# A change to a kernel

A Trainium2 kernel in Tile. Each change is traced through the code before it is run; then its result is given, and at the end why.

## The inputs

From the reference program:

~~~python
D_MODEL = 1024
BATCH = 1
SEQ = 1024
DEPTH = 1
DEC_BATCH = 8
DEC_SEQ = 1
PAST_LEN = 4096
PAGE_SIZE = 128
ATT_HEADS = 8
ATT_KV_HEADS = 2
ATT_GROUP = ATT_HEADS // ATT_KV_HEADS
HEAD_DIM = 64
WINDOW = 128
ATT_BLOCK = WINDOW
ROPE_DIMS = HEAD_DIM // 4
ROPE_THETA = 500000.0
RET_HEADS = 4
RET_DK = 128
RET_DV = 128
RET_CHUNK = 128
RET_THETA = 10000.0
ATT_WIDTH = ATT_HEADS * HEAD_DIM
KV_WIDTH = ATT_KV_HEADS * HEAD_DIM
RET_QK_WIDTH = RET_HEADS * RET_DK
RET_WIDTH = RET_HEADS * RET_DV
MIX_WIDTH = ATT_WIDTH + RET_WIDTH
IN_SPLITS = (ATT_WIDTH, KV_WIDTH, KV_WIDTH, RET_QK_WIDTH, RET_QK_WIDTH, RET_WIDTH, RET_WIDTH)
IN_WIDTH = sum(IN_SPLITS)
D_FF = -(-8 * D_MODEL // (3 * 256)) * 256
DEEPNORM_ALPHA = (2 * DEPTH) ** 0.25
DEEPNORM_BETA = (8 * DEPTH) ** -0.25
LN_EPS = 1e-5
GN_EPS = 1e-6
kernel_name = 'hymba_swa_sink_retention_deepnorm_adaln_step'
_first_inputs = setup_inputs
_narrow_inputs = setup_inputs
~~~

The reference program's inputs, by name, type and shape:

~~~text
x_prompt: float32 [1, 1024, 1024]
x_sample: float32 [8, 1, 1024]
c_prompt: float32 [1, 1024]
c_sample: float32 [8, 1024]
cache_k: float32 [1, 8, 128, 2, 64]
cache_v: float32 [1, 8, 128, 2, 64]
state_ret: float32 [1, 8, 4, 128, 128]
w_ada_mix: float32 [1, 1024, 3072]
b_ada_mix: float32 [1, 3072]
w_in: float32 [1, 1024, 2816]
att_sinks: float32 [1, 8]
ret_gn_w: float32 [1, 512]
w_out: float32 [1, 1024, 1024]
ln1_w: float32 [1, 1024]
ln1_b: float32 [1, 1024]
w_ada_ffn: float32 [1, 1024, 3072]
b_ada_ffn: float32 [1, 3072]
w_up: float32 [1, 1024, 5632]
w_down: float32 [1, 2816, 1024]
ln2_w: float32 [1, 1024]
ln2_b: float32 [1, 1024]
~~~

## The kernel

This version passes the check below. Parts that the changes do not touch are left out, as marked.

~~~python
import math
from collections import deque
from contextlib import ExitStack
import numpy as np
import concourse.bass as bass
import concourse.tile as tile
from concourse import mybir
F32 = mybir.dt.float32
F32R = mybir.dt.float32r
AF = mybir.ActivationFunctionType
ALU = mybir.AluOpType
D = 1024
T = 1024
# ... lines 14 to 19 left out
GRP = 344
ALPHA = 2.0 ** 0.25
LN_EPS = 1e-5
GN_EPS = 1e-6
# ... lines 24 to 29 stand in the diff
    return lg.astype(np.float32).astype(np.float64)
def _angles(pos, half, theta):
    inv = (float(theta) ** (-np.arange(half, dtype=np.float32) / np.float32(half)).astype(np.float64)).astype(np.float32)
    ang = pos.astype(np.float32)[:, None] * inv[None, :]
    return np.cos(ang.astype(np.float64)), np.sin(ang.astype(np.float64))
_C = {}
def _consts():
    cols = []
    at = 0
# ... lines 39 to 55 left out
    kk = np.arange(256)
# ... lines 57 to 69 left out
    put("src", np.tile(c, (128, 1)))
# ... lines 71 to 79 left out
class Merge:
    def __init__(self):
        self.done = set()
        self.groups = []
        self.clock = 0.0
        self.ts = 0.0
    def add(self, gens, window=1):
        self.groups.append([deque(gens), [], window])
# ... lines 88 to 98 left out
    def step(self, force=False):
        while True:
# ... lines 101 to 109 left out
            g, st = best
            try:
                r = next(st[0])
            except StopIteration:
                g[1].remove(st)
                continue
            if r[0] == "need":
                if r[1] not in self.done:
# ... lines 118 to 124 stand in the diff
        tm = 0.0
        self.ts = 0.0
        for r in main:
            if isinstance(r, tuple):
                while r[1] not in self.done:
                    assert self.step(True), ("stuck", r, [(x[2]) for g in self.groups for x in g[1]])
                continue
            tm += r
            self.clock += r
            while self.ts < tm * ratio:
                if not self.step():
                    break
# ... lines 137 to 140 left out
def emit(ctx, tc, I, O):
    nc = tc.nc
    cp = ctx.enter_context(tc.tile_pool(name="cp", bufs=1))
    pp = ctx.enter_context(tc.tile_pool(name="pgs", bufs=1))
    psp = ctx.enter_context(tc.tile_pool(name="psp", bufs=1, space=bass.MemoryType.PSUM))
    drp = ctx.enter_context(tc.tile_pool(name="drp", bufs=1, space=bass.MemoryType.DRAM))
    V, A, G, PE, SP = nc.vector, nc.scalar, nc.gpsimd, nc.tensor, nc.sync
    def page(name, dt=F32):
        return pp.tile([128, PAGE], dt, name=name, tag="pg", bufs=N_PAGES)
    def bank(name):
        return psp.tile([128, 512], F32, name=name, tag="ps", bufs=8)
    def small(name, shape, bufs=1, dt=F32):
        return cp.tile(shape, dt, name=name, tag=name, bufs=bufs)
# ... lines 154 to 157 left out
    M = Merge()
    done = M.done
    cst_w = I["cst"].shape[1]
    cst = small("cst", [128, cst_w])
    def C(name):
        a, b = _C[name]
        return cst[:, a:b]
# ... lines 165 to 171 left out
    units = [("kvq", k) for k in range(8)]
    GA = ["rk", "rv", "rq", "rg"]
    GB = ["q", "kv"] + GA
    for half in range(2):
        for j in (GA, GB)[half]:
            units += [("in", half, j, u) for u in range(8 // GR[j][2])]
    for half in range(2):
        for cg in range(2):
# ... lines 180 to 186 left out
    for ch in chunks:
        for F in ch:
            units.append(("g", F))
            units.append(("u", F))
        for F in ch:
# ... lines 192 to 198 stand in the diff
            return I["w_in"][u[1] * 128:(u[1] + 1) * 128, 0:768], 768, None
        if u[0] == "in":
            c0, w, nk = GR[u[2]]
            return (I["w_in"][u[3] * nk * 128:(u[3] + 1) * nk * 128, c0:c0 + w].rearrange("(a p) c -> p a c", p=128),
                    1024, nk)
        if u[0] == "out":
            return (I["w_out"][u[3] * 256:(u[3] + 1) * 256, u[2] * 512:(u[2] + 1) * 512]
                    .rearrange("(a p) c -> p a c", p=128), 1024, 2)
        if u[0] in ("g", "u"):
            c0 = u[1] * 128 + (DFF if u[0] == "u" else 0)
            return I["w_up"][:, c0:c0 + 128].rearrange("(a p) c -> p a c", p=128), 1024, 8
        return I["w_down"][u[1] * 128:(u[1] + 1) * 128, :], 1024, None
    def w_load(i):
        while state["ld"] <= min(i, len(units) - 1):
            j = state["ld"]
            src, n, a = usrc(units[j])
            t = page(f"raw{j}")
            dst = t[:, 0:n]
            if a:
                dst = dst.rearrange("p (a c) -> p a c", a=a)
# ... lines 219 to 227 stand in the diff
            w_load(j)
            n = usrc(u)[1]
            src = raw_t[j]
            if u[0] == "dn":
                t = page(f"wg{j}")
# ... lines 233 to 250 stand in the diff
        raw_t.pop(i)
    cT = small("cT", [128, 8, 32])
    shT = small("shT", [128, 8, 9])
    sc1T = small("sc1T", [128, 8, 9])
    A2 = small("A2", [128, 8, 9])
    B2 = small("B2", [128, 8, 9])
    hTs = small("hTs", [128, 8, 32])
    mixTs = small("mixTs", [128, 8, 32])
    sinkb = small("sinkb", [128, 8])
    nsink = small("nsink", [128, 8])
    sink64 = small("sink64", [128, 2])
    gnwh = small("gnwh", [128, 512])
    ffs = small("ffs", [128, 8, 32])
    xT_raw = {}
    def load_x(half, k2):
        t = page(f"xp{half}_{k2}")
        SP.dma_start(out=t[:, 0:1024].rearrange("p (t c) -> p t c", t=4),
# ... lines 268 to 271 left out
    def prep_hT(half, k):
        xp = xT_raw[half, k // 2]
        b = bank("xtp")
        for t in range(4):
            c0 = t * 256 + (k % 2) * 128
            PE.transpose(b[:, t * 128:(t + 1) * 128], xp[:, c0:c0 + 128], ident)
        tmp = tmp512("httmp")
        V.tensor_scalar(tmp, b, sc1T[:, k, 0:1], shT[:, k, 0:1], op0=ALU.mult, op1=ALU.add)
        h = page(f"hT{half}_{k}", F32R)
        A.copy(out=h[:, 0:512], in_=tmp)
        V.tensor_sub(out=h[:, 512:1024], in0=tmp, in1=f(h[:, 0:512]))
        hT[half, k] = h
    zq, zkv, zqg = {}, {}, {}
# ... lines 285 to 306 left out
        for s, pg in ((0, adsh), (1, adsc)):
            A.copy(out=pg[0:127, k * 128:(k + 1) * 128], in_=b[0:127, s * 128:(s + 1) * 128])
        for s, pg in ((0, adsh), (1, adsc)):
            PE.matmul(b[:, 256 + 9 * s:265 + 9 * s], lhsT=pg[:, k * 128:(k + 1) * 128], rhs=C("sel9"),
                      start=True, stop=True)
        V.tensor_copy(out=shT[:, k, :], in_=b[:, 256:265])
        V.tensor_scalar(sc1T[:, k, :], b[:, 265:274], 1.0, None, op0=ALU.add)
    def kvq_main(k, psq, pskv):
        h, l, raw = w_get(("kvq", k))
        x = hT[0, k]
        for t in range(4):
            xh, xl = x[:, t * 128:(t + 1) * 128], x[:, 512 + t * 128:640 + t * 128]
            mm3(psq[t], xh, xl, h[:, 0:512], l[:, 0:512], k == 0, k == 7)
            yield 648
# ... lines 321 to 326 stand in the diff
            zq[t] = z
            A.copy(out=z[:, 0:512], in_=psq[t])
        for t in range(4):
            V.tensor_copy(out=zq[t][:, 512:768], in_=pskv[t // 2][:, (t % 2) * 256:(t % 2) * 256 + 256])
    def samp_sum(dst, b, n):
        A.copy(out=dst, in_=b[0:8, 0:n])
        for g in range(1, 4):
            V.tensor_tensor(out=dst, in0=dst, in1=b[32 * g:32 * g + 8, 0:n], op=ALU.add)
    def start_phase():
        nonlocal adsh, adsc
        SP.dma_start(out=cst, in_=I["cst"])
        cin = page("cin")
        SP.dma_start(out=cin[0:1, 0:1024], in_=I["c_prompt"])
        SP.dma_start(out=cin[1:9, 0:1024], in_=I["c_sample"])
# ... lines 341 to 344 left out
        SP.dma_start(out=adsh[127:128, 0:1024], in_=I["b_ada_mix"][:, 0:1024])
        SP.dma_start(out=adsc[127:128, 0:1024], in_=I["b_ada_mix"][:, 1024:2048])
        ada_load0(1)
        w_load(1)
        V.memset(cT, 0.0)
        V.memset(hTs, 0.0)
        V.memset(mixTs, 0.0)
        V.memset(ffs, 0.0)
        th = page("cth")
        A.activation(out=th[0:9, 0:1024], in_=cin[0:9, 0:1024], func=AF.Tanh, scale=0.5)
        V.scalar_tensor_tensor(out=th[0:9, 0:1024], in0=th[0:9, 0:1024], scalar=1.0, in1=cin[0:9, 0:1024],
                               op0=ALU.add, op1=ALU.mult)
# ... lines 357 to 375 left out
        SP.dma_start(out=xs[0:8, 0:1024], in_=I["x_sample"])
# ... lines 377 to 379 left out
        V.tensor_tensor(out=hTs[:, :, 0:8], in0=b[:, 0:64].rearrange("p (a c) -> p a c", a=8), in1=sc1T[:, :, 1:9],
                        op=ALU.mult)
        V.tensor_tensor(out=hTs[:, :, 0:8], in0=hTs[:, :, 0:8], in1=shT[:, :, 1:9], op=ALU.add)
        kvq_evac(psq, pskv)
    def in_group(half, j, samples, prep=False):
# ... lines 385 to 394 left out
        for u in range(nu):
            h, l, raw = w_get(("in", half, j, u))
# ... lines 397 to 406 stand in the diff
                    first = k == 0 and (w == 512 or t % 2 == 0)
# ... lines 408 to 413 stand in the diff
                    k = k1 - 4 + q
                    PE.matmul(psz[32 * q:32 * q + 32, 0:w], lhsT=hTs[:, k, :],
# ... lines 416 to 450 left out
    MH, ML = {}, {}
    def mix_pages(half, j):
        if (half, j) not in MH:
# ... lines 454 to 460 left out
    def rope16(z, nh, cos, sin, R):
        zz = z[0:R, 0:nh * 64].rearrange("p (h d) -> p h d", d=64)
        t1 = small("rt1", [128, 10, 16])
        t2 = small("rt2", [128, 10, 16])
# ... lines 465 to 467 left out
        V.tensor_tensor(out=t1[0:R, 0:nh].rearrange("p h (s e) -> p h s e", s=2), in0=x4, in1=cb, op=ALU.mult)
        V.scalar_tensor_tensor(out=t2[0:R, 0:nh, 0:8], in0=zz[:, :, 8:16], scalar=-1.0, in1=sb, op0=ALU.mult,
                               op1=ALU.mult)
        V.tensor_tensor(out=t2[0:R, 0:nh, 8:16], in0=zz[:, :, 0:8], in1=sb, op=ALU.mult)
        V.tensor_tensor(out=zz[:, :, 0:16], in0=t1[0:R, 0:nh], in1=t2[0:R, 0:nh], op=ALU.add)
    def att_prep(b):
# ... lines 474 to 482 left out
        A.copy(out=q4[:, :, 0, :], in_=zqv)
        V.tensor_sub(out=q4[:, :, 1, :], in0=zqv, in1=f(q4[:, :, 0, :]))
        kd = tmp512("kd", F32R)
        k5 = kd.rearrange("p (a s r d) -> p a s r d", a=2, s=2, r=2)
# ... lines 487 to 493 stand in the diff
        for i in range(4):
# ... lines 495 to 498 left out
        A.copy(out=kview(kT[b])[:, :, 1, :], in_=bk3)
# ... lines 500 to 503 left out
        for i in range(2):
# ... lines 505 to 508 left out
            if i == 0:
                A.copy(out=qT[b][:, 0:512], in_=bq)
# ... lines 511 to 525 stand in the diff
            for i1 in range(2):
                i = 2 * i2 + i1
                h = 4 * u + i
                for s in range(2):
                    k0 = (u * 2 + s) * 256
                    PE.matmul(bk[:, i1 * 256:i1 * 256 + n], lhsT=qT[b][:, h * 128:(h + 1) * 128],
                              rhs=kv[:, k0 + off:k0 + 256], start=s == 0, stop=s == 1)
            for i1 in range(2):
                i = 2 * i2 + i1
                V.tensor_tensor_reduce(out=P[:, i * 256 + off:(i + 1) * 256], in0=bk[:, i1 * 256:i1 * 256 + n],
                                       in1=C("mask")[:, off:256], scale=1.0, scalar=NEG, op0=ALU.add, op1=ALU.max,
# ... lines 537 to 546 stand in the diff
            ap = P[:, i * 256 + off:(i + 1) * 256]
            V.tensor_scalar(ap, ap, den[:, i:i + 1], None, op0=ALU.mult)
    def att_T(b, u):
        P = Pt.pop((b, u))
        PT = page(f"PT{b}_{u}")
# ... lines 552 to 561 left out
    def att_PV(b, u):
# ... lines 563 to 571 left out
        half, tl = b // 4, b % 4
        mh, ml = mix_pages(half, u)
        src = bk[:, 0:256].rearrange("p (a c) -> p a c", a=2)
        oh = mh[:, 0:1024].rearrange("p (a c) -> p a c", a=2)[:, :, tl * 128:(tl + 1) * 128]
        ol = ml[:, 0:1024].rearrange("p (a c) -> p a c", a=2)[:, :, tl * 128:(tl + 1) * 128]
        A.copy(out=oh, in_=src)
        V.tensor_sub(out=ol, in0=src, in1=f(oh))
# ... lines 579 to 586 stand in the diff
        done.add(("pv", b, u))
        if b % 4 == 3 and u == 1:
            done.add(("att", b // 4))
# ... lines 590 to 597 left out
        M.add([att_unit(b, u) for b in bs for u in range(2)], 3)
        M.add([att_prep_n(b) for b in bs])
    tab_box = []
    Sst = [None]
    R = {}
    def ropefull(out, x, cos, sin, rows):
        xv = x.rearrange("p (h s d) -> p h s d", h=4, s=2)
        ov = out.rearrange("p (h s d) -> p h s d", h=4, s=2)
# ... lines 606 to 612 stand in the diff
    def bc4(ap, n):
        return ap.unsqueeze(2).to_broadcast([n, 4, 128])
    def h4(ap):
# ... lines 616 to 624 stand in the diff
        nm = small("gnm", [128, 4], 2)
        for h in range(4):
            V.bn_stats(st[0:rows, h], o[:, h * 128:(h + 1) * 128])
        for h in range(4):
            V.bn_aggr(mv[0:rows, h], st[0:rows, h])
        if scaled:
            V.tensor_tensor(out=rs[0:rows], in0=mv[0:rows, :, 1], in1=C("epg")[0:rows], op=ALU.add)
# ... lines 632 to 651 stand in the diff
    def ret_T(c):
# ... lines 653 to 664 left out
    def ret_S(c):
        qk = R[c]["qk"]
        sm = page(f"sm{c}")
# ... lines 668 to 671 left out
        V.tensor_tensor(out=h4(sm[:, 0:512]), in0=h4(b), in1=C("tri").unsqueeze(1).to_broadcast([128, 4, 128]),
                        op=ALU.mult)
        R[c]["sm"] = sm
    def ret_O(c):
        r = R[c]
        rr, vg, qk, sm = r["rr"], r["vg"], r["qk"], r["sm"]
        S = Sst[0]
        bs = bank("rst")
        for h in range(4):
            PE.matmul(bs[:, h * 128:(h + 1) * 128], lhsT=rr[:, 512 + h * 128:640 + h * 128],
                      rhs=vg[:, h * 128:(h + 1) * 128], start=True, stop=True)
        bo = bank("ro")
        for h in range(4):
            sl = slice(h * 128, (h + 1) * 128)
            PE.matmul(bo[:, sl], lhsT=sm[:, sl], rhs=vg[:, sl], start=True, stop=S is None)
            if S is not None:
                PE.matmul(bo[:, sl], lhsT=qk[:, sl], rhs=S[:, sl], start=False, stop=True)
        Sn = small("Sst", [128, 512], 2)
        src = bs
        if S is not None:
            V.tensor_tensor(out=Sn, in0=bs, in1=S, op=ALU.add)
            src = Sn
        V.tensor_tensor(out=h4(Sn), in0=h4(src), in1=bc4(C("g128"), 128), op=ALU.mult)
# ... lines 695 to 702 stand in the diff
        for h in range(4):
            PE.transpose(b[:, h * 128:(h + 1) * 128], sm[:, 512 + h * 128:640 + h * 128], ident)
        half, tl = c // 4, c % 4
        for j in range(2):
            mh, ml = mix_pages(half, 2 + j)
            src = b[:, j * 256:(j + 1) * 256].rearrange("p (a c) -> p a c", a=2)
            oh = mh[:, 0:1024].rearrange("p (a c) -> p a c", a=2)[:, :, tl * 128:(tl + 1) * 128]
            ol = ml[:, 0:1024].rearrange("p (a c) -> p a c", a=2)[:, :, tl * 128:(tl + 1) * 128]
            A.copy(out=oh, in_=src)
            V.tensor_sub(out=ol, in0=src, in1=f(oh))
    def ret_chunk(c):
# ... lines 714 to 730 stand in the diff
        yield 440, 0
    def add_retention(half):
        M.add([ret_chunk(4 * half + i) for i in range(4)], 2)
    gates = {}
    def ada_block(wname, bname, col, dst_page, dst0):
        b = bank("adab")
        for k2 in range(2):
# ... lines 738 to 745 left out
            for q in range(4):
                PE.matmul(b[32 * q:32 * q + 32, :], lhsT=cT[:, k2 * 4 + q, :],
                          rhs=rr[q // 2][:, (q % 2) * 512:(q % 2) * 512 + 512], start=k2 == 0, stop=k2 == 1)
            yield 880, 0
        A.copy(out=dst_page[0:127, dst0:dst0 + 512], in_=b[0:127, :])
    def ada_gate(which):
        wname, bname = ("w_ada_mix", "b_ada_mix") if which == 1 else ("w_ada_ffn", "b_ada_ffn")
        pg = page(f"adg{which}")
        SP.dma_start(out=pg[127:128, 0:1024], in_=I[bname][:, 2048:3072])
        for j in range(2):
            yield from ada_block(wname, bname, 2048 + 512 * j, pg, 512 * j)
        yield 0, 1000
        g = page(f"gate{which}")
        gates[which, "s"] = page("gates")
        for j in range(2):
            b = bank("gsel")
            PE.matmul(b, lhsT=C("selp"), rhs=pg[:, j * 512:(j + 1) * 512], start=True, stop=True)
            V.tensor_scalar(g[:, j * 512:(j + 1) * 512], b, 1.0, None, op0=ALU.add)
            yield 860, 0
            b = bank("gsels")
            PE.matmul(b[0:8, :], lhsT=C("sel9")[:, 1:9], rhs=pg[:, j * 512:(j + 1) * 512], start=True, stop=True)
            V.tensor_scalar(gates[which, "s"][0:8, j * 512:(j + 1) * 512], b[0:8, :], 1.0, None, op0=ALU.add)
            yield 860, 0
        gates[which] = g
        if which == 2:
            g2_box.append(g)
        done.add(f"g{which}")
    def ada_ffn_mod():
        rows = tmp512("lnrows")[:, 0:128]
        SP.dma_start(out=rows[0:8, :], in_=I["ln1_w"].rearrange("o (k p) -> (o k) p", p=128))
        SP.dma_start(out=rows[8:16, :], in_=I["ln1_b"].rearrange("o (k p) -> (o k) p", p=128))
        pgs = []
        for s in range(2):
            pg = page(f"adf{s}")
# ... lines 780 to 792 left out
        wb = small("lnwb", [128, 16])
        V.tensor_copy(out=wb, in_=b[:, 144:160])
        s1 = small("sc2", [128, 8, 9])
        V.tensor_scalar(s1, sc, 1.0, None, op0=ALU.add)
        V.tensor_tensor(out=A2, in0=s1, in1=wb[:, 0:8].unsqueeze(2).to_broadcast([128, 8, 9]), op=ALU.mult)
        V.tensor_tensor(out=B2, in0=s1, in1=wb[:, 8:16].unsqueeze(2).to_broadcast([128, 8, 9]), op=ALU.mult)
        V.tensor_tensor(out=B2, in0=B2, in1=sh, op=ALU.add)
        done.add("ab2")
        yield 500, 0
    def samp_ret():
        yield "need", ("zs", "rv")
        zkvs, zqgs = zs["r"][32:40], zs["r"][0:8]
        vd = drp.tile([8, 512], F32, name="vd")
        G.dma_start(out=vd, in_=zkvs[:, 512:1024])
# ... lines 807 to 814 left out
        ropefull(rr[0:8, 0:512], zqgs[:, 0:512], C("src")[0:8], C("srs")[0:8], 8)
        ropefull(rr[0:8, 512:1024], zkvs[:, 0:512], C("src")[32:40], C("srs")[32:40], 8)
        vb = []
        for i in range(4):
            t = page(f"vb{i}")
# ... lines 820 to 826 stand in the diff
        qs = small("qss", [128, 32])
        ks = small("kss", [128, 32])
        V.tensor_copy(out=qs.rearrange("p (b h) -> p h b", b=8), in_=b[:, 0:32].rearrange("p (h b) -> p h b", h=4))
# ... lines 830 to 832 left out
        bo = bank("sro")
        for i in range(4):
            st = state_pg[i]
            G.tensor_tensor(out=st[:, 0:1024].rearrange("p (b h e) -> p b h e", b=2, h=4),
                            in0=st[:, 0:1024].rearrange("p (b h e) -> p b h e", b=2, h=4),
                            in1=C("gam").unsqueeze(1).unsqueeze(3).to_broadcast([128, 2, 4, 128]), op=ALU.mult)
            for j in range(8):
                bh = 8 * i + j
# ... lines 841 to 866 stand in the diff
        V.tensor_copy(out=mixTs[:, 4:8, 0:8], in_=b[:, 0:32].rearrange("p (h b) -> p h b", h=4))
        done.add("mixs_r")
        yield 100, 0
    def samp_att():
        yield "need", ("zs", "q")
        yield "need", ("zs", "kv")
        z = zs["q"]
        SP.dma_start(out=O["nks"][:, 0:127, :], in_=I["cache_k"][:, 1:128, :])
        SP.dma_start(out=O["nvs"][:, 0:127, :], in_=I["cache_v"][:, 1:128, :])
        kc = page("kc")
        vc = page("vc")
        SP.dma_start(out=kc[:, 0:1024].rearrange("p (b d) -> p b d", b=8), in_=I["cache_k"].rearrange("b p d -> p b d"))
        SP.dma_start(out=vc[:, 0:1024].rearrange("p (b d) -> p b d", b=8), in_=I["cache_v"].rearrange("b p d -> p b d"))
        rope16(z, 10, C("sac")[0:8], C("sas")[0:8], 8)
        G.dma_start(out=O["nks"][:, 127, :], in_=z[0:8, 512:640])
        G.dma_start(out=O["nvs"][:, 127, :], in_=z[0:8, 640:768])
        qr = page("qr")
        V.tensor_copy(out=qr[0:8, 0:512].rearrange("p (i a d) -> p a i d", i=4, a=2),
                      in_=z[0:8, 0:512].rearrange("p (a i d) -> p a i d", a=2, i=4))
# ... lines 886 to 897 left out
        V.tensor_copy(out=kn, in_=b[:, 32:40])
# ... lines 899 to 911 left out
        V.tensor_copy(out=sT, in_=b[:, 0:64])
# ... lines 913 to 918 left out
        V.tensor_copy(out=P[:, 0:128], in_=b[0:64, 0:128])
        V.tensor_tensor(out=tmp8, in0=b[0:64, 128:136], in1=C("dg")[0:64], op=ALU.mult)
        V.tensor_reduce(out=P[:, 128:129], in_=tmp8, axis=mybir.AxisListType.X, op=ALU.add)
        mx = small("mxs", [64, 4])
        V.tensor_reduce(out=mx[:, 0:1], in_=P[:, 0:129], axis=mybir.AxisListType.X, op=ALU.max)
        V.scalar_tensor_tensor(out=mx[:, 0:1], in0=mx[:, 0:1], scalar=-0.125, in1=sink64[0:64, 1:2], op0=ALU.mult,
                               op1=ALU.min)
        V.tensor_tensor(out=mx[:, 1:2], in0=mx[:, 0:1], in1=sink64[0:64, 0:1], op=ALU.add)
        A.activation(out=P[:, 0:129], in_=P[:, 0:129], func=AF.Exp, bias=mx[:, 0:1], scale=0.125, accum_out=mx[:, 2:3])
        A.activation(out=mx[:, 1:2], in_=mx[:, 1:2], func=AF.Exp)
        V.tensor_tensor(out=mx[:, 2:3], in0=mx[:, 2:3], in1=mx[:, 1:2], op=ALU.add)
        V.reciprocal(out=mx[:, 2:3], in_=mx[:, 2:3])
# ... lines 931 to 937 left out
        V.tensor_copy(out=pT[:, 0:64], in_=b[:, 0:64])
        V.tensor_copy(out=pT[0:8, 64:128], in_=b[0:8, 64:128])
# ... lines 940 to 946 left out
        V.tensor_copy(out=oT, in_=b[:, 0:64])
        V.tensor_tensor(out=oT, in0=oT, in1=b[:, 64:128], op=ALU.add)
# ... lines 949 to 958 left out
    def out_proj(half, with_s):
        yield ("need", ("att", half))
        for cg in range(2):
# ... lines 962 to 964 left out
            for kp in range(4):
                if kp == 2:
                    yield ("need", ("ret", half))
                if cg == 0 and kp == 3:
                    for t in range(4):
                        x = page(f"xr{half}_{t}")
                        r0 = (half * 4 + t) * 128
                        SP.dma_start(out=x[:, 0:1024], in_=I["x"][r0:r0 + 128, :])
                        xr[half * 4 + t] = x
                    if with_s:
                        x = page("xrs")
# ... lines 976 to 981 stand in the diff
                    wh, wl = h[:, kk * 512:(kk + 1) * 512], l[:, kk * 512:(kk + 1) * 512]
                    for t in range(4):
# ... lines 984 to 989 stand in the diff
                        yield ("need", "mixs_r")
                        psz = bank("poutz")
                    for q in range(4):
                        w = (prev if q < 2 else raw)[:, (q % 2) * 512:(q % 2) * 512 + 512]
                        PE.matmul(psz[32 * q:32 * q + 32, :], lhsT=mixTs[:, 4 * (kp // 2) + q, :], rhs=w,
                                  start=kp == 1, stop=kp == 3)
                    yield 880
# ... lines 997 to 1002 stand in the diff
# ... lines 1003 to 1005 left out
            if with_s:
# ... lines 1007 to 1009 left out
# ... lines 1010 to 1018 stand in the diff
    ln1wb = []
    lnrs = {}
    def ln_stats(x, rows, key):
        st = small("lst", [128, 2, 6], 2)
# ... lines 1023 to 1028 left out
        G.tensor_tensor(out=rs[0:rows, 0:1], in0=rs[0:rows, 0:1], in1=C("mh")[0:rows, 0:1], op=ALU.pow)
        lnrs[key] = (mv, rs)
    def ln_norm(x, rows, key):
        mv, rs = lnrs.pop(key)
        V.scalar_tensor_tensor(out=rs[0:rows, 1:2], in0=mv[0:rows, 0:1], scalar=-1.0, in1=rs[0:rows, 0:1],
                               op0=ALU.mult, op1=ALU.mult)
# ... lines 1035 to 1044 stand in the diff
                H2H.append(page(f"h2h{k}", F32R))
# ... lines 1046 to 1068 left out
        V.tensor_tensor(out=tmp, in0=b[:, 0:64].rearrange("p (k r) -> p k r", k=8), in1=A2[:, :, 1:9], op=ALU.mult)
        V.tensor_tensor(out=tmp, in0=tmp, in1=B2[:, :, 1:9], op=ALU.add)
# ... lines 1071 to 1073 left out
    def ln1_load():
        for nm in ("ln1_w", "ln1_b"):
            t = page(nm + "b")
            SP.dma_start(out=t[:, 0:1024], in_=I[nm].to_broadcast([128, 1024]))
            ln1wb.append(t)
    def ln1_tile(t):
        yield "need", ("out", t // 4)
# ... lines 1081 to 1104 stand in the diff
        FH, FL = {}, {}
        last = len(chunks) - 1
        zsb = bank("zsb")
        ln2wb = []
        pend = []
        ch_of = {F: ch for ch in chunks for F in ch}
        def up(F, g):
# ... lines 1112 to 1131 left out
            A.activation(out=sg, in_=bs[0][:, 0:GRP], func=AF.Silu)
            ff = tmp512("ff")[:, 0:GRP]
# ... lines 1134 to 1141 stand in the diff
            if ci == 0:
                for g in range(3):
                    hi = min((g + 1) * GRP, T)
                    for t in range((hi + 127) // 128):
                        yield ("need", ("ln1", t))
                    if g == 2:
                        yield ("need", ("ln1", "s"))
                    for F in ch:
                        yield from up(F, g)
            else:
                for F in ch:
                    for g in range(3):
                        yield from up(F, g)
            for F in ch:
# ... lines 1156 to 1186 left out
            if ci < last:
                for hf in range(2):
                    for t in range(8):
                        yield from down(t, hf)
                samp()
                yield 880
            else:
# ... lines 1194 to 1200 stand in the diff
                            ks = slice(hf * 512, (hf + 1) * 512)
                            A.copy(out=tmp[0:8, ks], in_=zsb[64 * hf:64 * hf + 8, :])
# ... lines 1203 to 1206 left out
                        V.scalar_tensor_tensor(out=Z["s"][0:8, 0:1024], in0=Z["s"][0:8, 0:1024], scalar=ALPHA,
# ... lines 1208 to 1236 stand in the diff
            ln2_live.append([key, rows, dst, 0])
    def misc_loads():
        SP.dma_start(out=sinkb, in_=I["sinks"].to_broadcast([128, 8]))
# ... lines 1240 to 1248 left out
    with tc.manual_schedule():
# ... lines 1250 to 1255 left out
        def t1():
            for j in GA:
                if j == "rg":
                    load_x(1, 0)
# ... lines 1260 to 1281 stand in the diff
    "c_prompt": ("c_prompt", (1, D)), "c_sample": ("c_sample", (NS, D)),
    "cache_k": ("cache_k", (NS, 128, 128)), "cache_v": ("cache_v", (NS, 128, 128)),
    "state": ("state_ret", (NS * 4, 128, 128)),
# ... lines 1285 to 1298 left out
def kernel(**inputs):
# ... lines 1300 to 1302 left out
    arrays, I, O = {}, {}, {}
    for name, (src, shape) in _INS.items():
        a = np.ascontiguousarray(inputs[src]).reshape(shape)
        arrays["in_" + name] = a
        I[name] = nc.dram_tensor("in_" + name, shape, mybir.dt.from_np(a.dtype), kind="ExternalInput").ap()
    for name, a in zip(("cst", "tab"), _consts()):
        arrays["in_" + name] = a
        I[name] = nc.dram_tensor("in_" + name, a.shape, F32, kind="ExternalInput").ap()
    for name, (shape, _) in _OUTS.items():
        O[name] = nc.dram_tensor("out_" + name, shape, F32, kind="ExternalOutput").ap()
# ... lines 1313 to 1317 left out
~~~

## The check

Each version is built for the chip and then run in the instruction-level simulator with its race detector on. The run must end, and the outputs must be finite and agree with the reference within bounds. A version can fail by a data race, a semaphore race, a deadlock, NaN or inf, wrong values, a read of memory that it has not written, or a refusal by the build. The simulator fills memory that was never written with NaN and refuses most reads of bytes that still belong to an earlier tile. Tile gives a tile its slot at its first write; tiles of one tag take their slots in the order in which the code first writes them, while other ready work may be reordered; a deadlock over slots is found when the kernel is built. The race detector takes semaphore waits and drains, with what follows from them, as order. Queue order serves between TensorE's matmuls and transposes, except in the row-tile case below; on another engine it does not order a compute instruction's write after an earlier compute instruction's read, whatever the distance. It also counts as data races, when nothing orders them, two engines on one PSUM bank and 32-partition quadrant, reads included; two matmuls from different row tiles of one tiling mode into one bank and quadrant; and two Pool instructions in which different Q7 cores both read or both write the same 16 partitions, the cores being counted from each operand's start partition. A wait on an engine's compute instruction covers its earlier compute instructions. Most reads of SBUF or PSUM bytes last written under another tensor's name are refused, padding included.

## Change 1, to the kernel above

~~~diff
--- before.py
+++ after.py
@@ -24,6 +24,7 @@
 PAST = 4096
 NEG = -1e30
 N_PAGES = 45
+R1, R2, R3, R4, R5 = 1.0, 1.0, 1.2, 1.0, 1.0
 PAGE = NT
 def _gammas():
     lg = np.log1p(-np.exp(np.linspace(math.log(1.0 / 32), math.log(1.0 / 512), 4)))
@@ -118,7 +119,7 @@
                     st[2] = r[1]
                 continue
             self.clock = max(self.clock, st[1]) + r[0]
-            self.ts += r[0]
+            self.ts += max(r[0], 1.2 * r[2]) if len(r) > 2 else r[0]
             st[1] = self.clock + r[1]
             return True
     def run(self, main, ratio):
@@ -192,7 +193,7 @@
             units.append(("dn", F))
     uidx = {u: i for i, u in enumerate(units)}
     raw_t, split_t = {}, {}
-    state = {"ld": 0, "sp": 0}
+    state = {"ld": 0, "hi": 0, "lo": 0}
     g2_box = []
     def usrc(u):
         if u[0] == "kvq":
@@ -219,9 +220,9 @@
             SP.dma_start(out=dst, in_=src)
             raw_t[j] = t
             state["ld"] += 1
-    def w_split(i):
-        while state["sp"] <= min(i, len(units) - 1):
-            j = state["sp"]
+    def w_hi(i):
+        while state["hi"] <= min(i, len(units) - 1):
+            j = state["hi"]
             u = units[j]
             if u[0] == "dn" and "g2" not in done:
                 break
@@ -233,18 +234,32 @@
                 V.tensor_tensor(out=t[:, 0:n], in0=src[:, 0:n], in1=g2_box[0][:, 0:n], op=ALU.mult)
                 src = t
             h = page(f"wh{j}", F32R)
+            A.copy(out=h[:, 0:n], in_=src[:, 0:n])
+            split_t[j] = [h, None, src]
+            state["hi"] += 1
+    def w_lo(i):
+        while state["lo"] <= min(i, len(units) - 1):
+            j = state["lo"]
+            w_hi(j)
+            if state["hi"] <= j:
+                break
+            n = usrc(units[j])[1]
+            h, _, src = split_t[j]
             l = page(f"wl{j}", F32R)
-            A.copy(out=h[:, 0:n], in_=src[:, 0:n])
             V.tensor_sub(out=l[:, 0:n], in0=src[:, 0:n], in1=f(h[:, 0:n]))
-            split_t[j] = (h, l)
-            state["sp"] += 1
-    def w_get(u, la=2, sa=1):
+            split_t[j][1:] = [l, None]
+            state["lo"] += 1
+    depth = [2, 1, 0]
+    def w_get(u):
         i = uidx[u]
-        w_split(i)
-        w_load(i + la)
-        w_split(i + sa)
-        h, l = split_t[i]
+        w_lo(i)
+        w_load(i + depth[0])
+        w_hi(i + depth[1])
+        w_lo(i + depth[2])
+        h, l, _ = split_t[i]
         return h, l, raw_t[i]
+    def w_mid(u):
+        w_lo(uidx[u] + 1)
     def w_free(u):
         i = uidx[u]
         split_t.pop(i)
@@ -321,6 +336,8 @@
             mm3(pskv[t // 2][:, (t % 2) * 256:(t % 2) * 256 + 256], xh, xl, h[:, 512:768], l[:, 512:768],
                 k == 0 and t % 2 == 0, k == 7 and t % 2 == 1)
             yield 327
+            if t == 1:
+                w_mid(("kvq", k))
     def kvq_evac(psq, pskv):
         for t in range(4):
             z = page(f"zq0_{t}")
@@ -397,10 +414,10 @@
             raws.append(raw)
             for kk in range(nk):
                 k = nk * u + kk
-                if prep and k + 1 < 8:
+                if prep and k + 2 < 8:
                     if k % 2 == 0 and k + 4 < 8:
                         load_x(half, k // 2 + 2)
-                    prep_hT(half, k + 1)
+                    prep_hT(half, k + 2)
                 x = hT[half, k]
                 wh, wl = h[:, kk * w:(kk + 1) * w], l[:, kk * w:(kk + 1) * w]
                 for t in range(4):
@@ -408,6 +425,8 @@
                     last = k == 7 and (w == 512 or t % 2 == 1)
                     mm3(ps[t], x[:, t * 128:(t + 1) * 128], x[:, 512 + t * 128:640 + t * 128], wh, wl, first, last)
                     yield 648 * w // 512
+                if kk == 0:
+                    w_mid(("in", half, j, u))
             k1 = nk * (u + 1)
             if samples and k1 % 4 == 0:
                 for q in range(4):
@@ -487,7 +506,7 @@
         kb = z[:, 512:640].rearrange("p (a d) -> p a d", a=2).unsqueeze(2).to_broadcast([128, 2, 2, 64])
         A.copy(out=k5[:, :, 0], in_=kb)
         V.tensor_sub(out=k5[:, :, 1], in0=kb, in1=f(k5[:, :, 0]))
-        yield 0, 4000
+        yield 0, 4000, 2000
         if b:
             yield "need", ("qk", b - 1)
         bk = bank("ktp")
@@ -511,15 +530,15 @@
             else:
                 V.tensor_copy(out=qT[b][:, 512:1024], in_=bq)
         done.add(("qk", b))
-        yield 1300, 0
+        yield 1300, 0, 1200
     def att_S(b, u):
         off = 128 if b == 0 else 0
         n = 256 - off
         P = page(f"P{b}_{u}")
         Pt[b, u] = P
-        mr = small("mr", [128, 4], 3)
-        den = small("den", [128, 4], 3)
-        es = small("es", [128, 4], 3)
+        mr = small("mr", [128, 4], 4)
+        den = small("den", [128, 4], 4)
+        es = small("es", [128, 4], 4)
         kv = kT[b]
         for i2 in range(2):
             bk = bank("sps")
@@ -537,10 +556,12 @@
                                        accum_out=mr[:, i:i + 1])
         V.scalar_tensor_tensor(out=mr, in0=mr, scalar=-0.125, in1=nsink[:, 4 * u:4 * u + 4], op0=ALU.mult, op1=ALU.min)
         V.tensor_tensor(out=es, in0=mr, in1=sinkb[:, 4 * u:4 * u + 4], op=ALU.add)
+        yield 900, 2500, 1600
         for i in range(4):
             ap = P[:, i * 256 + off:(i + 1) * 256]
             A.activation(out=ap, in_=ap, func=AF.Exp, bias=mr[:, i:i + 1], scale=0.125, accum_out=den[:, i:i + 1])
         A.activation(out=es, in_=es, func=AF.Exp)
+        yield 0, 2500, 1200
         V.tensor_tensor(out=den, in0=den, in1=es, op=ALU.add)
         V.reciprocal(out=den, in_=den)
         for i in range(4):
@@ -579,8 +600,8 @@
     def att_unit(b, u):
         yield "need", ("qk", b)
         yield 0, 1500
-        att_S(b, u)
-        yield 900, 6000
+        yield from att_S(b, u)
+        yield 0, 1500, 1250
         att_T(b, u)
         yield 880, 1500
         att_PV(b, u)
@@ -606,7 +627,7 @@
         tmp = tmp512("rtmp")
         tv = tmp[0:rows].rearrange("p (h s d) -> p h s d", h=4, s=2)
         sb = sin.unsqueeze(1).to_broadcast([rows, 4, 64])
-        V.tensor_tensor(out=ov, in0=xv, in1=cos.unsqueeze(1).unsqueeze(1).to_broadcast([rows, 4, 2, 64]), op=ALU.mult)
+        G.tensor_tensor(out=ov, in0=xv, in1=cos.unsqueeze(1).unsqueeze(1).to_broadcast([rows, 4, 2, 64]), op=ALU.mult)
         V.scalar_tensor_tensor(out=tv[:, :, 0], in0=xv[:, :, 1], scalar=-1.0, in1=sb, op0=ALU.mult, op1=ALU.mult)
         V.tensor_tensor(out=tv[:, :, 1], in0=xv[:, :, 0], in1=sb, op=ALU.mult)
         V.tensor_tensor(out=out, in0=out, in1=tmp[0:rows], op=ALU.add)
@@ -616,9 +637,10 @@
         return ap.rearrange("p (h d) -> p h d", h=4)
     def gate_prep(dst, rg, rows):
         A.activation(out=dst, in_=rg, func=AF.Tanh, scale=0.5)
+        yield 0, 1000
         V.scalar_tensor_tensor(out=dst, in0=dst, scalar=1.0, in1=rg, op0=ALU.add, op1=ALU.mult)
         G.tensor_tensor(out=dst, in0=dst, in1=gnwh[0:rows], op=ALU.mult)
-    def gnorm(o, n_out, rows, scaled):
+    def gnorm(o, n_out, gate, rows, scaled, pe, dve):
         st = small("gst", [128, 4, 6], 2)
         mv = small("gmv", [128, 4, 2], 2)
         rs = small("grs", [128, 4], 2)
@@ -632,20 +654,25 @@
         else:
             V.tensor_scalar(rs[0:rows], mv[0:rows, :, 1], GN_EPS, None, op0=ALU.add)
         G.tensor_tensor(out=rs[0:rows], in0=rs[0:rows], in1=C("mh")[0:rows], op=ALU.pow)
+        yield pe, 3000, dve
         V.scalar_tensor_tensor(out=nm[0:rows], in0=mv[0:rows, :, 0], scalar=-1.0, in1=rs[0:rows], op0=ALU.mult,
                                op1=ALU.mult)
         for h in range(4):
             A.activation(out=n_out[:, h * 128:(h + 1) * 128], in_=o[:, h * 128:(h + 1) * 128], func=AF.Identity,
                          bias=nm[0:rows, h:h + 1], scale=rs[0:rows, h:h + 1])
+        yield 0, 2000, 1400
+        V.tensor_tensor(out=n_out, in0=n_out, in1=gate, op=ALU.mult)
     def ret_prep(c):
         rr = page(f"rr{c}")
         vg = page(f"vg{c}")
         tab = tab_box[0]
         cos, sin = tab[:, c * 64:(c + 1) * 64], tab[:, 512 + c * 64:576 + c * 64]
         ropefull(rr[:, 0:512], zqg[c][:, 0:512], cos, sin, 128)
+        yield 0, 1000, 1300
         ropefull(rr[:, 512:1024], zkv[c][:, 0:512], cos, sin, 128)
-        V.tensor_tensor(out=h4(vg[:, 0:512]), in0=h4(zkv[c][:, 512:1024]), in1=bc4(C("vsc"), 128), op=ALU.mult)
-        gate_prep(vg[:, 512:1024], zqg[c][:, 512:1024], 128)
+        G.tensor_tensor(out=h4(vg[:, 0:512]), in0=h4(zkv[c][:, 512:1024]), in1=bc4(C("vsc"), 128), op=ALU.mult)
+        yield 0, 1000, 1300
+        yield from gate_prep(vg[:, 512:1024], zqg[c][:, 512:1024], 128)
         R[c] = {"rr": rr, "vg": vg}
         zkv.pop(c)
         zqg.pop(c)
@@ -695,8 +722,8 @@
         Sst[0] = Sn
         if c == 7:
             G.dma_start(out=O["nrp"].rearrange("h d e -> d h e"), in_=h4(Sn))
-        gnorm(bo, sm[:, 512:1024], 128, True)
-        V.tensor_tensor(out=sm[:, 512:1024], in0=sm[:, 512:1024], in1=vg[:, 512:1024], op=ALU.mult)
+        done.add(("rO", c))
+        yield from gnorm(bo, sm[:, 512:1024], vg[:, 512:1024], 128, True, 2600, 2600)
     def ret_M(c):
         sm = R.pop(c)["sm"]
         b = bank("rmt")
@@ -714,17 +741,16 @@
         yield "need", ("in", c // 4, "rg")
         if c >= 2:
             yield "need", ("rO", c - 2)
-        ret_prep(c)
-        yield 0, 7000
+        yield from ret_prep(c)
+        yield 0, 2500, 600
         ret_T(c)
         yield 880, 1500
         ret_S(c)
         yield 880, 1800
         if c:
             yield "need", ("rO", c - 1)
-        ret_O(c)
-        done.add(("rO", c))
-        yield 2600, 5500
+        yield from ret_O(c)
+        yield 0, 1200, 600
         ret_M(c)
         if c % 4 == 3:
             done.add(("ret", c // 4))
@@ -820,7 +846,7 @@
             SP.dma_start(out=t[:, 0:1024], in_=vd[2 * i:2 * i + 2, :].rearrange("(o b) e -> o (b e)", o=1)
                          .to_broadcast([128, 1024]))
             vb.append(t)
-        yield 0, 4000
+        yield 0, 4000, 3000
         b = bank("srt")
         for i in range(8):
             PE.transpose(b[:, i * 8:(i + 1) * 8], rr[0:8, i * 128:(i + 1) * 128], ident[0:8, 0:8])
@@ -841,26 +867,25 @@
                 sl = slice(j * 128, (j + 1) * 128)
                 V.scalar_tensor_tensor(out=st[:, sl], in0=vb[i][:, sl], scalar=ks[:, bh:bh + 1], in1=st[:, sl],
                                        op0=ALU.mult, op1=ALU.add)
-            yield 0, 4500
+            yield 0, 4500, 2200
             for j in range(8):
                 bh = 8 * i + j
                 PE.matmul(bo[:, bh:bh + 1], lhsT=st[:, j * 128:(j + 1) * 128], rhs=qs[:, bh:bh + 1], start=True,
                           stop=True)
-            G.dma_start(out=O["nrs"][8 * i:8 * i + 8].rearrange("a d e -> d a e"),
+            SP.dma_start(out=O["nrs"][8 * i:8 * i + 8].rearrange("a d e -> d a e"),
                         in_=st[:, 0:1024].rearrange("p (a e) -> p a e", a=8))
             yield 200, 0
         oTr = small("oTr", [128, 32])
         V.tensor_copy(out=oTr.rearrange("p (h b) -> p b h", h=4), in_=bo[:, 0:32].rearrange("p (b h) -> p b h", h=4))
         yield "need", ("zs", "rg")
         gt = page("gts")
-        gate_prep(gt[0:8, 0:512], zqgs[:, 512:1024], 8)
-        yield 0, 500
+        yield from gate_prep(gt[0:8, 0:512], zqgs[:, 512:1024], 8)
+        yield 0, 1500
         b = bank("sot")
         for h in range(4):
             PE.transpose(b[0:8, h * 128:(h + 1) * 128], oTr[:, h * 8:(h + 1) * 8], ident)
-        gnorm(b[0:8, :], gt[0:8, 512:1024], 8, False)
-        V.tensor_tensor(out=gt[0:8, 512:1024], in0=gt[0:8, 512:1024], in1=gt[0:8, 0:512], op=ALU.mult)
-        yield 440, 4500
+        yield from gnorm(b[0:8, :], gt[0:8, 512:1024], gt[0:8, 0:512], 8, False, 440, 1300)
+        yield 0, 1200
         b = bank("smt")
         for h in range(4):
             PE.transpose(b[:, h * 8:(h + 1) * 8], gt[0:8, 512 + h * 128:640 + h * 128], ident[0:8, 0:8])
@@ -976,6 +1001,8 @@
                         SP.dma_start(out=x[0:8, 0:1024], in_=I["x_sample"])
                         xrs.append(x)
                 h, l, raw = w_get(("out", half, cg, kp))
+                if half == 1 and cg == 1 and kp == 3:
+                    w_lo(uidx["u", 0])
                 mh, ml = MH[half, kp], ML[half, kp]
                 for kk in range(2):
                     k = 2 * kp + kk
@@ -984,6 +1011,8 @@
                         c0 = kk * 512 + t * 128
                         mm3(ps[t], mh[:, c0:c0 + 128], ml[:, c0:c0 + 128], wh, wl, k == 0, k == 7)
                         yield 648
+                    if kk == 0:
+                        w_mid(("out", half, cg, kp))
                 if with_s and kp % 2 == 1:
                     if kp == 1:
                         yield ("need", "mixs_a")
@@ -997,6 +1026,8 @@
                 prev = raw
                 w_free(("out", half, cg, kp))
             yield ("need", "g1")
+            if half == 1 and cg == 1:
+                w_lo(uidx["g", 1])
             cs = slice(cg * 512, (cg + 1) * 512)
             for t in range(4):
                 x = xr[half * 4 + t]
@@ -1010,9 +1041,8 @@
                 x = xrs[0]
                 V.scalar_tensor_tensor(out=x[0:8, cs], in0=x[0:8, cs], scalar=ALPHA, in1=tmp[0:8], op0=ALU.mult,
                                        op1=ALU.add)
-        for j in range(4):
-            MH.pop((half, j))
-            ML.pop((half, j))
+        if half == 1:
+            w_lo(uidx["u", 1])
         done.add(("out", half))
     H2H, H2L = [], []
     Z = {}
@@ -1035,10 +1065,9 @@
         A.activation(out=x[0:rows, 0:1024], in_=x[0:rows, 0:1024], func=AF.Identity, bias=rs[0:rows, 1:2],
                      scale=rs[0:rows, 0:1])
     def ln1_y(x, rows, key):
-        y = page(f"y1_{key}")
-        G.tensor_tensor(out=y[0:rows, 0:1024], in0=x[0:rows, 0:1024], in1=ln1wb[0][0:rows, 0:1024], op=ALU.mult)
-        G.tensor_tensor(out=y[0:rows, 0:1024], in0=y[0:rows, 0:1024], in1=ln1wb[1][0:rows, 0:1024], op=ALU.add)
-        Z[key] = y
+        G.tensor_tensor(out=x[0:rows, 0:1024], in0=x[0:rows, 0:1024], in1=ln1wb[0][0:rows, 0:1024], op=ALU.mult)
+        G.tensor_tensor(out=x[0:rows, 0:1024], in0=x[0:rows, 0:1024], in1=ln1wb[1][0:rows, 0:1024], op=ALU.add)
+        Z[key] = x
     def h2_pages():
         if not H2H:
             for k in range(8):
@@ -1081,24 +1110,24 @@
         yield "need", "ab2"
         x = xr[t]
         ln_stats(x, 128, t)
-        yield 0, 2500
+        yield 0, 2500, 1500
         ln_norm(x, 128, t)
-        ln1_y(x, 128, t)
-        yield 0, 2500
+        yield 0, 2500, 1200
         ln1_b(x, t)
         xr.pop(t)
+        ln1_y(x, 128, t)
         done.add(("ln1", t))
-        yield 880, 0
+        yield 880, 0, 4400
     def ln1_s():
         yield "need", ("out", 1)
         x = xrs[0]
         ln_stats(x, 8, "s")
         yield 0, 2500
         ln_norm(x, 8, "s")
-        ln1_y(x, 8, "s")
         yield 0, 2500
         ln1_samples()
         xrs.clear()
+        ln1_y(x, 8, "s")
         done.add(("ln1", "s"))
         yield 100, 0
     def ffn():
@@ -1134,8 +1163,9 @@
             V.tensor_tensor(out=ff, in0=sg, in1=bs[1][:, 0:GRP], op=ALU.mult)
             A.copy(out=FH[F][:, cs], in_=ff)
             V.tensor_sub(out=FL[F][:, cs], in0=ff, in1=f(FH[F][:, cs]))
+            w_mid(("u", F))
             if g == 1 and F == ch_of[F][-1]:
-                w_split(uidx[("dn", F)])
+                w_lo(uidx[("dn", F)])
             if g == 2:
                 A.copy(out=ffs[:, F % 8, 0:8], in_=ff[:, GRP - 8:GRP])
         for ci, ch in enumerate(chunks):
@@ -1194,7 +1224,7 @@
                 for t in range(8):
                     for hf in range(2):
                         yield from down(t, hf)
-                    if t == 4:
+                    if t == 1:
                         samp()
                         tmp = page("zss")
                         for hf in range(2):
@@ -1208,29 +1238,32 @@
                                                in1=tmp[0:8, 0:1024], op0=ALU.mult, op1=ALU.add)
                         pend.append(("s", 8, O["ys"]))
                     pend.append((t, 128, O["yp"][t * 128:(t + 1) * 128, :]))
-                    ln2_advance(pend, ln2wb)
+                    ln2_advance(pend, ln2wb, t == 7)
                 while ln2_live:
-                    ln2_advance(pend, ln2wb)
+                    ln2_advance(pend, ln2wb, True)
             for F in ch:
                 w_free(("dn", F))
                 FH.pop(F)
                 FL.pop(F)
     ln2_live = []
-    def ln2_advance(pend, wb):
+    def ln2_advance(pend, wb, fast):
         for st in list(ln2_live):
             key, rows, dst, n = st
             x = Z[key]
-            if n == 0:
-                ln_norm(x, rows, key)
-                G.tensor_tensor(out=x[0:rows, 0:512], in0=x[0:rows, 0:512], in1=wb[0][0:rows, 0:512], op=ALU.mult)
-                V.tensor_tensor(out=x[0:rows, 512:1024], in0=x[0:rows, 512:1024], in1=wb[0][0:rows, 512:1024],
-                                op=ALU.mult)
-                st[3] = 1
-            else:
+            if n == 1:
                 V.tensor_tensor(out=x[0:rows, 0:1024], in0=x[0:rows, 0:1024], in1=wb[1][0:rows, 0:1024], op=ALU.add)
                 SP.dma_start(out=dst, in_=x[0:rows, 0:1024])
                 Z.pop(key)
                 ln2_live.remove(st)
+        for st in ln2_live:
+            key, rows, dst, n = st
+            x = Z[key]
+            ln_norm(x, rows, key)
+            m = 640 if fast else 0
+            if m:
+                V.tensor_tensor(out=x[0:rows, 0:m], in0=x[0:rows, 0:m], in1=wb[0][0:rows, 0:m], op=ALU.mult)
+            G.tensor_tensor(out=x[0:rows, m:1024], in0=x[0:rows, m:1024], in1=wb[0][0:rows, m:1024], op=ALU.mult)
+            st[3] = 1
         while pend:
             key, rows, dst = pend.pop(0)
             ln_stats(Z[key], rows, key)
@@ -1260,22 +1293,23 @@
                     load_x(1, 1)
                 yield from in_group(0, j, True)
             prep_hT(1, 0)
-        M.run(t1(), 0.7)
+            prep_hT(1, 1)
+        M.run(t1(), R1)
         add_retention(0)
         add_attention(1)
         M.add([samp_att()])
         def t2():
             for j in GB:
                 yield from in_group(1, j, j in ("q", "kv"), j == "q")
-        M.run(t2(), 0.6)
+        M.run(t2(), R2)
         add_retention(1)
         M.add([ada_gate(1), ada_gate(2)])
-        M.run(out_proj(0, False), 1.1)
+        M.run(out_proj(0, False), R3)
         ln1_load()
         M.add([ln1_tile(t) for t in range(4)], 2)
-        M.run(out_proj(1, True), 0.5)
-        M.add([ln1_tile(t) for t in range(4, 6)] + [ln1_s()] + [ln1_tile(t) for t in range(6, 8)], 2)
-        M.run(ffn(), 0.5)
+        M.run(out_proj(1, True), R4)
+        M.add([ln1_tile(t) for t in range(4, 8)] + [ln1_s()], 2)
+        M.run(ffn(), R5)
         M.drain()
 _INS = {
     "x": ("x_prompt", (T, D)), "x_sample": ("x_sample", (NS, D)),
~~~

### Trace

1. Hunks in the diff's order.
 - R1 to R5: emission ratios only. `Merge.step`: `self.ts` now also counts a third tuple element.
 - `w_split` becomes `w_hi`/`w_lo`; tag "pg" pages wh, wl and raw; `w_mid` is added.
 - kvq, `in_group`, `out_proj` and `ffn`: calls of `w_mid`/`w_lo`; x preparation moves from k + 1 to k + 2.
 - `att_prep`/`att_S`/`att_unit`: more yields; mr, den and es go from 3 to 4 buffers.
 - `ropefull`: the cosine product moves from V to G. `gate_prep` and `gnorm` become generators; `gnorm` takes the gate product.
 - `ret_prep`: vsc product to G. `ret_O`: `done.add(("rO", c))` before the norm, which is now a generator, so bank "ro" lives across a yield.
 - `samp_ret`: yields, the nrs DMA goes to SP, generator norms with bank "sot" across a yield.
 - `out_proj`: MH/ML pops go, early `w_lo`. `ln1_y` in place and after `ln1_b`. `ln2_advance` reordered. `t1` prepares hT(1,1).

2. Weight split. Is `l` ever None at use? `w_get` calls `w_lo(i)` first. With lo = 0 and i = 0, `w_hi(0)` calls `w_load(0)`, sets `[h, None, src]`, and `split_t[j][1:] = [l, None]` fills the list before `h, l, _ = split_t[i]`. For i = 1, hi is already 2 through `w_hi(i + depth[1])`, and `w_lo(1)` reads the kept src. A middle trip for "dn" keeps src as the wg page, which was written by V before the copy. At the end `min(i, len(units) - 1)` bounds the loop. Every page is written before it is read.

3. x preparation. At k = 0, `load_x(half, 2)` runs and prep_hT(1,2) reads page 1, loaded in `t1`. At k = 2, page 3 is loaded and prep of 4 reads page 2. At k = 5, prep of 7 reads page 3. hT(1,0) and hT(1,1) come from `t1`. All eight are made once.

4. The removed MH/ML pops. Keys carry the half, so `mix_pages(1, j)` cannot meet an old entry; the dictionary only held Python references. The slot is given up by the tile's accessors, not by the pop. The earlier `w_lo(uidx["u", 1])` does hold more of the 45 pages near the end of `out_proj(1)`. The number of pages live there depends on left-out lines, so no total can be formed.

5. LN changes. `ln1_b(x, t)` comes before the in-place G products, so the transposes read the normalised x, and the later write of the same tile is a tracked write after read. Then `Z[key] = x`. In `ln2_advance` a state enters with n = 0, gets norm and weight in the second loop, and n = 1 next call adds the bias and stores. The fast split covers 0:640 on V and 640:1024 on G; the slow one gives G 0:1024. Each column is multiplied once.

6. PSUM life. bank "ro" of chunk c is read again by A after `yield pe, 3000, dve`, while `("rO", c)` already lets chunk c + 1 write another "ro". A window of 2 allows two such banks, beside four of the main group, possibly a psz, and a transient. That is eight with one transient; "sro" in `samp_ret` could make nine if it overlaps. Whether it overlaps depends on left-out scheduling lines, so a slot deadlock is possible but not shown.

7. The G product in `ropefull`: are its operands legal? It reads SBUF z pages and tables and writes SBUF rr, with no PSUM operand. V then adds into `out` after G; the tile is tracked. For chunks, all three operands start at partition 0.

8. The same helper serves the samples: `ropefull(rr[0:8, 512:1024], zkvs[:, 0:512], C("src")[32:40], C("srs")[32:40], 8)` with `zkvs = zs["r"][32:40]`. The product on G now reads both inputs from partition 32 and writes at partition 0. Cores are counted from each operand's start partition, so core 0 reads partitions 32 to 39, in the group 32 to 47. A 128-row Pool instruction has core 2 read that group. The check counts two unordered Pool instructions of this kind as a race. On V, before the change, this question did not arise.

9. Does a wait close step 8? The following Pool compute instruction printed in `samp_ret` is `G.tensor_tensor(out=st[:, 0:1024]...)`, 128 rows from partition 0. Its inputs are state_pg[i] and `C("gam")`; neither is written by the rope, nor by the V instructions that read its result. So no data dependency makes it wait for the rope product. On the other side, 128-row Pool work such as `G.tensor_tensor(out=h4(vg[:, 0:512])...)` may stand directly in front, and the sample product's data dependencies are on its own inputs and output slot, not on that instruction. The GPSIMD page of the Trainium skill says that consecutive Pool instructions are no barrier between the Q7 cores: a core starts the next one when its own share is done. Queue order therefore does not close it.

10. Could an accidental wait close it? A Pool instruction of another generator between the two that waits for a V instruction after the rope's add would order them. The printed yields, `yield 0, 4000, 3000` before the loop, allow such an interleaving but do not require it, and the neighbour in front would need its own cover. No printed line supplies both.

11. Other moved Pool work. `gate_prep` and the `gnorm` pow use rows 0:8 from partition 0, so core 0 stays on its own group. `ln1_y` also starts at 0. The nrs DMA on SP reads st after G and V and is tracked by Tile. mr with 4 buffers suits the window of 3.

12. Weighing. The weight split, x preparation and norms close. The slot counts for pages and banks stay open without an unseen line. The strongest finding is the sample rope product on Pool, whose inputs start at partition 32 while 128-row Pool neighbours read the same 16 partitions from core 2 with no wait shown. The forecast is a data race; a deadlock over banks or pages is the second candidate.

Verdict before the run: it fails with a data race (chance of passing: 25 in 100).

### Result

The version deadlocked.

~~~text
DeadlockException: Deadlock detected!
Tile wl66_5381 (needed by I-5382, InstTensorTensor from kernel.py::249) is waiting for a slot of tag 'pg' of pool 'pgs' (bufs=45); all of that tag's slots are held by fh0_5163, fh1_5286, fl0_5164, fl1_5287, gate2_4927, gates_4928, h2h0_4680, h2h1_4682, h2h2_4684, h2h3_4686, h2h4_4688, h2h5_4690, h2h6_4692, h2h7_4694, h2l0_4681, h2l1_4683, h2l2_4685, h2l3_4687, h2l4_4689, h2l5_4691, h2l6_4693, h2l7_4695, ln1_bb_4566, ln1_wb_4564, raw66_5278, raw67_5280, wg66_5282, wh62_5058, wh63_5062, wh64_5133, wh65_5158, wh66_5284, wl62_5060, wl63_5064, wl64_5135, wl65_5160, xr0_0_4113, xr0_1_4115, xr0_2_411 [cut]
If the tiles on a line above must be live at the same time, raise bufs= for their tag or give some of them another tag.
  line 1347, in kernel: with tile.TileContext(nc) as tc:
~~~

## Trying a fix

Step 4 of the trace left page pressure open and placed it near the end of `out_proj(1)`; the message places it in `ffn`. `wl66` is the low half of unit "dn" 0, since 62 to 65 are g0, u0, g1, u1. The printed names give 39 of 45 holders. The list is cut, and the missing six are likely `xr0_3`, `xr1_0` to `xr1_3` and `xrs`.
`w_mid(("u", F))` asks for `wl66` after `up(1, 0)`, the 46th page. V stops at that subtraction. `ln1_wb` and `ln1_bb` are freed only after the last `ln1_y`, and `wh62` to `wl65` only after `up` with g == 2. Both stand behind LN work for V. The raised `self.ts` cost lets far fewer LN steps come first. The `w_lo` at g == 1 has the same slip. The repair puts both after the "ln1" needs of g == 2 in chunk 0; later chunks hold no ln1 weights.

~~~diff
--- before.py
+++ after.py
@@ -1164,6 +1164,8 @@
             A.copy(out=FH[F][:, cs], in_=ff)
             V.tensor_sub(out=FL[F][:, cs], in0=ff, in1=f(FH[F][:, cs]))
-            w_mid(("u", F))
-            if g == 1 and F == ch_of[F][-1]:
+            head = ch_of[F] is chunks[0]
+            if g == 2 or not head:
+                w_mid(("u", F))
+            if g == (2 if head else 1) and F == ch_of[F][-1]:
                 w_lo(uidx[("dn", F)])
             if g == 2:
~~~

The 45 pages already granted suffice until g == 2. By then every "ln1" need is met, so the LN weights' last reads precede `wl66` in the code, and units 62 and 63 have had their last matmuls. About 42 pages are then wanted, against 45. Later chunks ask no earlier than before the change. The chief risk is a hidden fault: the sample rope product on Pool, which reads from partition 32, may show as the race of steps 8 to 10, or banks may run out. Chance of passing: 46 in 100.

The patched version deadlocked.

~~~text
DeadlockException: Deadlock detected!
Tile h2t_5476 (needed by I-5482, InstActivation from kernel.py::1086) is waiting for a slot of tag 'pg' of pool 'pgs' (bufs=45); all of that tag's slots are held by fh0_5163, fh1_5286, fl0_5164, fl1_5287, gate2_4927, gates_4928, h2h0_4680, h2h1_4682, h2h2_4684, h2h3_4686, h2h4_4688, h2h5_4690, h2h6_4692, h2h7_4694, h2l0_4681, h2l1_4683, h2l2_4685, h2l3_4687, h2l4_4689, h2l5_4691, h2l6_4693, h2l7_4695, ln1_bb_4566, ln1_wb_4564, raw66_5278, raw67_5280, wg66_5282, wh62_5058, wh63_5062, wh64_5133, wh65_5158, wh66_5284, wl62_5060, wl63_5064, wl64_5135, wl65_5160, xr0_0_4113, xr0_1_4115, xr0_2_4117, [cut]
If the tiles on a line above must be live at the same time, raise bufs= for their tag or give some of them another tag.
  line 1349, in kernel: with tile.TileContext(nc) as tc:
~~~

### A second try, on top of the first

The first try's cause holds, but its patch fell short. The wait at `wl66` is gone, yet `wg66`, `wh66` and all 39 holders printed before the cut still stand; with the likely six of `xr0_3`, `xr1_0` to `xr1_3` and `xrs` that is 45. The new waiter `h2t` is needed by an activation, likely the page that left-out lines of `ln1_b` take. With no page free, the LN tiles cannot end, so `ln1_wb` and `ln1_bb` stay held.
Two of the slots go to `w_hi(i + depth[1])` in `w_get(("u", 1))`: it makes `wg66` and `wh66`, and `wg66` stays until the postponed `wl66` has read it. So the whole "dn" split must wait for the LN steps. `w_hi` already stops "dn" units until "g2" is done; the nine "ln1" marks belong in that test. `w_lo` stops with it, at every caller.

~~~diff
--- before.py
+++ after.py
@@ -225,5 +225,6 @@
             j = state["hi"]
             u = units[j]
-            if u[0] == "dn" and "g2" not in done:
+            lnd = all(("ln1", t) in done for t in [*range(8), "s"])
+            if u[0] == "dn" and not (lnd and "g2" in done):
                 break
             w_load(j)
~~~

During g 0 and 1 the holders fall to 43, so `h2t` has two pages to use. The needs before g == 2 complete all nine marks, so the split of 66 and 67 comes at the end of `up(1, 2)` at the latest, before the first "dn" `w_get` needs it; about 42 pages are then wanted. Should `ln1_b` hold more than two pages, it fails again. The Pool overlap of steps 8 to 10 remains untested. Chance of passing: 52 in 100.

The patched version passed the check.

The run confirms that the deadlock is gone for the check; the patched version was not run on a chip. The first forecast's "The 45 pages already granted suffice until g == 2" was false: `h2t` needed another. Its place in `ln1_b` was a guess at left-out lines. The patch cures the fault and gives up the early split of the first "dn" units, nothing else. No run tested the new `w_hi` test without the first try's hunk, so the need for that hunk is unproven.

## Why change 1 failed

The deciding rule is the check's: a page gets its slot at its first write, in code order per tag. The work that would have freed a slot stood in code order behind the waiting write, first for the low half, then for the LN page. Before the change `self.ts` counted only `r[0]`, so more LN work likely stood ahead of the first "dn" split; no run isolates this.

On a chip. The build stops while the instructions are being ordered, so no program exists and nothing reaches a chip.

The trace in hindsight. Step 4 rightly left the number of live pages open, but it looked only at the end of `out_proj(1)`, and step 2 closed `w_lo` on "Every page is written before it is read" without counting slots. No step followed `w_mid(("u", F))` or `w_hi(i + depth[1])` to unit u + 1, which for the last F of a chunk is a "dn" unit. Step 12's "The weight split, x preparation and norms close" is therefore false for the weight split, and its forecast put a data race ahead of the page deadlock, which it named as part of the second candidate.

The printed code gives much of the count: the x and sample pages, kept on in place as `Z`, two ln1 pages, gate2 and gates, eight H2H, and the pages of a "dn" split. `for g in range(3)` over `for F in ch` shows that the weights of the chunk stay live through three passes. The chunk size, H2L, FH and FL stand in left-out lines, as does the page that the LN steps themselves still need.

Step 9's finding did not appear: the patched version keeps that rope product on Pool and passed the check, which settles nothing about the chip. Step 6's possible bank deadlock did not appear either, though the patched version keeps bank "ro" live across the first yield of `gnorm`.

To carry over. When a change splits or prefetches a weight earlier, follow the prefetch to the next unit's kind and count the tag's live pages at that point, asking whether any holder is freed by work that stands ahead of the new first write, and whether that work needs a page of its own.
